# A change to a kernel

A Trainium2 kernel in raw Bass. Each change is traced through the code before it is run; then its result is given, and at the end why.

## The inputs

From the reference program:

~~~python
D_MODEL = 1024
BATCH = 1
SEQ = 256
DEPTH = 1
CHUNK = 64
N_HEADS_A = 16
HEAD_A = D_MODEL // N_HEADS_A
WIDTH_A = N_HEADS_A * HEAD_A
D_DECAY_LORA = 64
D_AAA_LORA = 64
D_GATE_LORA = 160
GN_EPS = 64e-5
SPLITS_A = (WIDTH_A, WIDTH_A, WIDTH_A, D_DECAY_LORA, D_AAA_LORA, D_GATE_LORA)
COLS_A = sum(SPLITS_A)
GMLP_CHUNK = 2 * CHUNK
N_GROUPS_B = 8
GROUP_B = 128
WIDTH_B = N_GROUPS_B * GROUP_B
LN_EPS = 1e-5
N_BRANCHES = 2
IN_COLS = COLS_A + 2 * WIDTH_B + N_BRANCHES * D_MODEL
N_EXPERTS = 32
TOP_K = 4
D_FF_EXPERT = D_MODEL
SWIGLU_LIMIT = 7.0
SWIGLU_ALPHA = 1.702
MOE_BLOCK = 128
RMS_EPS = 1e-5
kernel_name = "hybrid_rwkv7_gmlp_gated_moe_block"
_drawn_inputs = setup_inputs
def setup_inputs(seed: int = 0) -> dict:
    key = jax.random.key(seed)
    ks = jax.random.split(key, 32)
    L, D = DEPTH, D_MODEL
    f32 = jnp.float32
    def nrm(k, shape, scale):
        return jax.random.normal(k, shape, f32) * scale
    return {
        "x": jax.random.normal(ks[0], (BATCH, SEQ, D), f32),
        "norm1_g": 1.0 + nrm(ks[1], (L, D), 0.05),
        "w_in": nrm(ks[2], (L, D, IN_COLS), D ** -0.5),
        "b_gate": nrm(ks[3], (L, N_BRANCHES * D), 0.1),
        "time_mix": jax.random.uniform(ks[4], (L, COLS_A), f32),
        "w_decay_up": nrm(ks[5], (L, D_DECAY_LORA, WIDTH_A), D_DECAY_LORA ** -0.5),
        "w0": jax.random.uniform(ks[6], (L, WIDTH_A), f32, minval=-5.0, maxval=-1.0),
        "a_up": nrm(ks[7], (L, D_AAA_LORA, WIDTH_A), D_AAA_LORA ** -0.5),
        "a0": nrm(ks[8], (L, WIDTH_A), 0.1),
        "g_up": nrm(ks[9], (L, D_GATE_LORA, WIDTH_A), D_GATE_LORA ** -0.5),
        "k_k": 0.85 + nrm(ks[10], (L, WIDTH_A), 0.05),
        "k_a": 1.0 + nrm(ks[11], (L, WIDTH_A), 0.05),
        "r_k": nrm(ks[12], (L, WIDTH_A), 0.1),
        "gn_w": 1.0 + nrm(ks[13], (L, WIDTH_A), 0.05),
        "gn_b": nrm(ks[14], (L, WIDTH_A), 0.02),
        "ln_v_g": 1.0 + nrm(ks[15], (L, WIDTH_B), 0.05),
        "ln_v_b": nrm(ks[16], (L, WIDTH_B), 0.02),
        "w_spatial": nrm(ks[17], (L, N_GROUPS_B, GMLP_CHUNK, GMLP_CHUNK), GMLP_CHUNK ** -0.5),
        "b_spatial": 1.0 + nrm(ks[18], (L, N_GROUPS_B, GMLP_CHUNK), 0.1),
        "w_out": nrm(ks[19], (L, D, D), D ** -0.5),
        "norm2_g": 1.0 + nrm(ks[20], (L, D), 0.05),
        "w_router": nrm(ks[21], (L, D, N_EXPERTS), D ** -0.5),
        "b_router": nrm(ks[22], (L, N_EXPERTS), 0.01),
        "w_gate_up": nrm(ks[23], (L, N_EXPERTS, D, 2 * D_FF_EXPERT), D ** -0.5),
        "b_gate_up": nrm(ks[24], (L, N_EXPERTS, 2 * D_FF_EXPERT), 0.02),
        "w_down": nrm(ks[25], (L, N_EXPERTS, D_FF_EXPERT, D), D_FF_EXPERT ** -0.5),
        "b_down": nrm(ks[26], (L, N_EXPERTS, D), 0.02),
        "norm_f_g": 1.0 + nrm(ks[27], (D,), 0.05),
    }
def setup_inputs(seed=0):
    import zlib
    import numpy as np
    out = dict(_drawn_inputs(seed))
    spreads = {}
    factors = {'a0': 2.706, 'gn_b': 3.046, 'ln_v_b': 4.28, 'b_gate_up': 5.598, 'b_down': 6.461}
    for name, (base, spread) in spreads.items():
        noise = np.random.default_rng([zlib.crc32(name.encode()), seed]).standard_normal(out[name].shape)
        drawn = base * np.exp(spread * noise) if base else spread * noise
        out[name] = __import__('jax').numpy.asarray(drawn.astype(out[name].dtype))
    for name, factor in factors.items():
        out[name] = (out[name] * factor).astype(out[name].dtype)
    return out
~~~

## The kernel

This version passes the check below. Parts that the changes do not touch are left out, as marked.

~~~python
import numpy as np
import concourse.bass as bass
from concourse import mybir
from contextlib import ExitStack
T, D = 256, 1024
P = 128
KT = D // P
TB = T // P
HEADS, HD = 16, 64
CH = 64
NCH = T // CH
PAIRS = HEADS * NCH
# ... lines 13 to 17 left out
EXPERTS, TOPK = 32, 4
FF = D
SLOTS = 64
# ... lines 21 to 23 left out
VEC, VROWS = {}, 0
# ... lines 25 to 56 left out
def build(nc, cst, x, norm1_g, w_in, b_gate, time_mix, w_decay_up, w0, a_up, a0, g_up, k_k, k_a, r_k,
# ... lines 58 to 61 left out
    V, S, G, E = nc.vector, nc.scalar, nc.gpsimd, nc.tensor
    MUL, ADD, SUB = ALU.mult, ALU.add, ALU.subtract
    ctx = ExitStack()
    with ctx:
        KB = 1024
# ... lines 67 to 82 left out
        vec = keep.take("vec", VROWS + KT)
        dvec = keep.take("dvec", MIXES + KT)
        xacc = keep.take("xacc", TB * D)
        small = keep.take("small", 512)
# ... lines 87 to 101 left out
        FRONT = QREG + 2304
# ... lines 103 to 146 left out
        PIECE = 8 * FF
        HALF = D // 2
        SLOT_AT = [SREG, SREG + 32 * KB, FRONT + 29 * KB, VREG, WREG]
        RING = len(SLOT_AT)
        PIECES = EXPERTS * 3
# ... lines 152 to 155 left out
        oh = [m4.take(f"oh{b}", TB * 2 * SLOTS) for b in range(2)]
# ... lines 157 to 165 left out
        x2p = at("x2p", FRONT + 5888 + 2 * KB, TB * D)
# ... lines 167 to 171 left out
        nf = m4.take("nf", D)
        wr = at("wr", FRONT + 28 * KB, KT * EXPERTS)
        xT = [xacc[:, b * D:(b + 1) * D] for b in range(2)]
# ... lines 175 to 181 left out
        def C(name, rows=slice(0, P)):
            a, n = CST[name]
            return cs_[rows, a:a + n]
        def vcol(name, i=0):
            return vec[:, VEC[name][0] + i:VEC[name][0] + i + 1]
# ... lines 187 to 189 left out
        def bank(b, lo=0, n=512, parts=slice(0, P)):
            return ps[parts, 512 * b + lo:512 * b + lo + n]
        def sem(name):
            return ctx.enter_context(nc.semaphore(name))
        misc = [sem(f"misc_loaded{i}") for i in range(2)]
# ... lines 195 to 209 stand in the diff
        class Own:
            def __init__(self, eng):
                self.eng, self.n = eng, {}
            def __call__(self, name):
                self.n[name] = self.n.get(name, 0) + 1
# ... lines 215 to 270 left out
        def dec_at(b, first):
            return dec[b][:, :].rearrange("p (q t) -> p q t", q=NCH)[:, :, first:first + CH]
        def gu_piece(e, i):
            return i if e == 0 else 3 * e - 1 + i
        def dn_piece(e):
# ... lines 276 to 285 stand in the diff
            with eng.register("more_passes") as count:
                def read_count():
                    eng.wait_ge(sm["npass_ready"], 1)
                    eng.reg_load(count, npass[0:1, 0:1])
                one_pass(0, read_count)
                with eng.If_ne(count, 1):
                    last = eng.value_load(npass[0:1, 0:1], min_val=1, max_val=T // SLOTS)
                    with eng.Fori(1, last) as p:
                        one_pass(p)
        def after(p, e):
            return p * EXPERTS + e
        OUT_BANK, GU_BANK, DN_BANK, MISC_BANK = 0, 4, 6, 7
        LAST = EXPERTS - 1
        def at_place(e):
            return (GU_BANK, uc) if e == LAST else (DN_BANK, aT)
# ... lines 301 to 308 stand in the diff
            sp.dma_start(xacc[:, 0:D], x[0, 0:P, :]).then_inc(x_in, 16)
            sp.dma_start(xacc[:, D:2 * D], x[0, P:T, :]).then_inc(x_in, 16)
            sp.dma_start(cs_[:, :], cst).then_inc(misc[0], 16)
            sp.wait_ge(sm["zeroed"], 1)
            for name, src in (("w0", w0[0]), ("a0", a0[0]), ("k_k", k_k[0]), ("k_a", k_a[0]), ("r_k", r_k[0])):
                r = VEC[name][0]
                sp.dma_start(vrow[r:r + KT, :], src.rearrange("(r p) -> r p", p=P)).then_inc(sm["rows_in"], 16)
            for n, (c0, w) in enumerate(a_cols):
                if n >= 8:
                    sp.wait_ge(sm["proj_done"], n - 7)
                sp.dma_start(unit(n % 8).rearrange("p (k n) -> p k n", k=KT)[:, :, 0:w], w_in_v[:, :, c0:c0 + w]).then_inc(unit_sem("a", n), 16)
            for n in range(2):
                sp.wait_ge(sm["proj_done"], NA - 3 if n == 0 else NA)
                sp.dma_start(unit(4 - 4 * n, 4).rearrange("p (k n) -> p k n", k=KT), w_in_v[:, :, V0 + 512 * n:V0 + 512 * (n + 1)]).then_inc(unit_sem("v", n), 16)
            for j, c0 in enumerate(f_loads):
                if j < 4:
                    sp.wait_ge(sm["pv_done"], 2 * (j // 2) + 2)
                else:
                    sp.wait_ge(sm["f_done"], 2 * (j - 4) + 2)
                sp.dma_start(unit((2 * j + 4) % 8, 2).rearrange("p (k n) -> p k n", k=KT), w_in_v[:, :, c0:c0 + 2 * P]).then_inc(unit_sem("f", j), 16)
            def out_weights(*ks):
                for k in ks:
                    sp.wait_ge(sm["f_done"], 2 * (8 + k // 2) + 2)
                    sp.dma_start(unit((k + 4) % 8), w_out[0, k * P:(k + 1) * P, :]).then_inc(unit_sem("o", k), 16)
            gu_v = w_gate_up[0].rearrange("e (k p four) n -> e k p (four n)", p=P, four=4)
            dn_v = w_down[0].rearrange("e (p eight) n -> e p (eight n)", p=P, eight=8)
            pieces = [gu_v[0, 0], gu_v[0, 1]]
            for e in range(1, EXPERTS):
                pieces += [gu_v[e, 0], gu_v[e, 1], dn_v[e - 1]]
            pieces += [dn_v[EXPERTS - 1]]
# ... lines 339 to 346 stand in the diff
                    load(n, i * w, (i + 1) * w, part_full[n, i] if i else ring_full[slot_of(n)])
            out_weights(0, 1)
            sp.wait_ge(sm["y_done"], 2)
            load_part(0, 0)
            out_weights(2, 3, 4, 5)
            sp.wait_ge(sm["y_done"], 3)
            load_part(0, 1)
            out_weights(6, 7)
            sp.wait_ge(sm["gl_done"], KT)
            load_part(2, 0)
            sp.wait_ge(sm["y_done"], NCH)
            load_part(1, 0)
            load_part(1, 1)
# ... lines 360 to 379 stand in the diff
                            load_tail(n)
                        else:
                            load(n, 0, PIECE, ring_full[slot_of(n)])
            more_passes(sp, weights)
            sp.wait_ge(sm["fin_ready"], 2)
            sp.dma_start(out[0, 0:P, :], xacc[:, 0:D]).then_inc(sm["stored"], 16)
            sp.wait_ge(sm["fin_ready"], 4)
            sp.dma_start(out[0, P:T, HALF:D], xacc[:, D + HALF:2 * D]).then_inc(sm["stored"], 16)
            sp.wait_ge(sm["stored"], 32)
        @block.gpsimd
        def _(pool):
            nc.gpsimd.memset(vrow[0:VROWS, :], 0.0).then_inc(sm["zeroed"], 1)
            pool.wait_ge(sm["zeroed"], 1)
# ... lines 393 to 401 left out
            pool.dma_start(upw[0:LORA, :], w_decay_up[0]).then_inc(sm["upw_in"], 16)
            pool.dma_start(upw[LORA:P, :], a_up[0]).then_inc(sm["upw_in"], 16)
            pool.wait_ge(sm["up_done"], KT)
            pool.dma_start(bsp[:, :], b_spatial[0].rearrange("g i -> (g i)").partition_broadcast(P)).then_inc(sm["aff_in"], 16)
            pool.wait_ge(sm["feat_ready"], KT)
            pool.dma_start(wsr[:, :].rearrange("i (g j) -> i g j", g=GROUPS),
                           w_spatial[0].rearrange("g i j -> i g j")).then_inc(sm["ws_in"], 16)
            pool.dma_start(lng[:, :], ln_v_g[0].partition_broadcast(P)).then_inc(sm["aff_in"], 16)
            pool.dma_start(lnb[:, :], ln_v_b[0].partition_broadcast(P)).then_inc(sm["aff_in"], 16)
            pool.wait_ge(sm["x_st"], 16)
            pool.dma_start(gu1[:, :], g_up[0, 0:P, :]).then_inc(sm["gu_in"], 16)
            pool.dma_start(gu2[:, :], g_up[0, P:GLORA, :]).then_inc(sm["gu_in"], 16)
            pool.wait_ge(sm["sp_out"], GROUPS)
            pool.wait_ge(sm["x21_out"], 2)
            pool.dma_start(wr[:, :].rearrange("p (h j n) -> p h j n", h=2, j=4),
                           w_router[0].rearrange("(h p j) n -> p h j n", h=2, j=4)).then_inc(sm["late_in"], 16)
            pool.dma_start(br[:, :], b_router[0].partition_broadcast(P)).then_inc(sm["late_in"], 16)
            pool.dma_start(bd, b_down[0]).then_inc(sm["b_in"], 16)
# ... lines 420 to 426 stand in the diff
            own = Own(act)
            act.wait_ge(sm["zeroed"], 1)
            for name, src in (("mix_r", time_mix[0, 0:D]), ("mix_v", time_mix[0, 2 * D:3 * D]), ("b_ga", b_gate[0, 0:D]),
                              ("b_gb", b_gate[0, D:2 * D]), ("gn_w", gn_w[0]), ("gn_b", gn_b[0])):
                r = VEC[name][0]
                act.dma_start(vrow[r:r + KT, :], src.rearrange("(r p) -> r p", p=P)).then_inc(sm["rows_in"], 16)
            act.wait_ge(sm["eps_ready"], 1)
            act_(small[:, 63:64], small[:, 60:61], ACT.Sqrt).then_inc(sm["xrms"], 1)
            own("xrms")
            act.wait_ge(x_in, 32)
            for tb in range(TB):
                if tb:
                    act.wait_ge(sm["sumsq"], tb)
                act_(xj[:, :], xacc[:, tb * D:(tb + 1) * D], ACT.Square, accum_out=small[:, tb:tb + 1]).then_inc(sm["sumsq"], 1)
                own("sumsq")
            act.wait_ge(sm["sumsq"], 2)
            act.wait_ge(misc[0], 16)
            act_(small[:, 2:4], small[:, 0:2], ACT.Sqrt, scale=1.0 / D, bias=small[:, 60:61]).then_inc(sm["xrms"], 1)
            own("xrms")
            def unshifted(n, dst, rows=P):
                act.wait_ge(sm["proj_done"], n + 1)
# ... lines 448 to 450 left out
                act_(dst[r, :], proj_slot(n)[r, :], ACT.Identity, scale=dvec[r, m_:m_ + 1]).then_inc(sm["z_copied"], 1)
# ... lines 452 to 530 left out
            for hh in range(2):
                for k in range(2):
                    lo, l0 = HD * hh + 32 * k, 64 * hh + 32 * k
# ... lines 534 to 553 left out
            for hh in range(2):
                for k in range(2):
                    lo, l0 = HD * hh + 32 * k, 64 * hh + 32 * k
# ... lines 557 to 618 left out
            def last_slots_out(p):
                act.wait_ge(sm["pieces_read"], quarters_read(p, PIECES - 1))
                b, slots = dn_place(LAST)
                act_(slots[:, :], bank(b), ACT.Copy).then_inc(sm["ysl_out"], 1)
            def slots_out(p, e):
                act.wait_ge(sm["pieces_read"], quarters_read(p, dn_piece(e)))
                act_(ysl[:, :], bank(DN_BANK), ACT.Copy).then_inc(sm["ysl_out"], 1)
            def moe(p, read_count=None):
                if read_count is None:
                    last_slots_out(p - 1)
                for e in range(EXPERTS + 1):
                    if 2 <= e < EXPERTS:
                        slots_out(p, e - 2)
                    if e >= 1:
                        act.wait_ge(sm["oht_done"], after(p, e))
                        act_(oht[(e - 1) % 2][:, :], bank(MISC_BANK, 0, T), ACT.Copy).then_inc(sm["oht_out"], 1)
                        act.wait_ge(sm["at_done"], after(p, e))
                        b, turned = at_place(e - 1)
                        act_(turned[:, :], bank(b), ACT.Copy).then_inc(sm["at_out"], 1)
                    if e == EXPERTS:
                        slots_out(p, e - 2)
# ... lines 640 to 645 stand in the diff
                    if e == EXPERTS and read_count is not None:
                        read_count()
            more_passes(act, moe)
            act_(small[:, 63:64], small[:, 60:61], ACT.Sqrt).then_inc(sm["xrms"], 1)
            own("xrms")
            done = act.value_load(npass[0:1, 0:1], min_val=1, max_val=T // SLOTS)
            last_slots_out(done - 1)
            for tb in range(TB):
                act.wait_ge(sm["sc_done"], done * TB + tb)
                act_(x2p[:, 0:D], ps[:, 2 * tb * 512:(2 * tb + 2) * 512], ACT.Square, accum_out=small[:, 20 + tb:21 + tb]).then_inc(sm["sumsq"], 1)
                own("sumsq")
                act_(small[:, 22 + tb:23 + tb], small[:, 20 + tb:21 + tb], ACT.Sqrt, scale=1.0 / D, bias=small[:, 60:61]).then_inc(sm["xrms"], 1)
                own("xrms")
            act.wait_ge(sm["fin_ready"], 3)
            act.dma_start(out[0, P:T, 0:HALF], xacc[:, D:D + HALF]).then_inc(sm["third_stored"], 16)
            act.wait_ge(sm["third_stored"], 16)
        @block.vector
        def _(dve):
# ... lines 664 to 666 left out
            V.memset(small[:, 62:63], GN_EPS).then_inc(sm["eps_ready"], 1)
            own("eps_ready")
            for b in range(2):
                V.memset(dec[b][:, 0:NCH * (CH + 1):CH + 1], 1.0).then_inc(sm["ones_set"], 1)
            dve.wait_ge(sm["xrms"], 2)
            link(V.reciprocal(small[:, 4:6], small[:, 2:4]))
            for tb in range(TB):
                V.tensor_scalar(xn[:, tb * D:(tb + 1) * D], xacc[:, tb * D:(tb + 1) * D], small[:, 4 + tb:5 + tb], None, MUL).then_inc(sm["xn_ready"], 1)
            dve.wait_ge(sm["vec_ps"], 1)
            V.tensor_copy(vec[:, 0:VROWS], bank(4, 0, VROWS)).then_inc(sm["vec_ready"], 1)
            V.tensor_copy(vec[:, VROWS:VROWS + KT].rearrange("p (i r) -> p r i", r=4), bank(4, P, KT).rearrange("p (r i) -> p r i", r=4)).then_inc(sm["vec_ready"], 1)
# ... lines 678 to 690 left out
                V.scalar_tensor_tensor(dst[r, 1:T], proj_slot(n)[r, 0:T - 1], col[r, :], dst[r, 1:T], MUL, ADD).then_inc(sm["mixed"], 1)
# ... lines 692 to 695 left out
                V.tensor_scalar(nk[:, c * T:(c + 1) * T], bank(6, 0, T), 1e-24, None, ALU.max).then_inc(sm["nrm_out"], 1)
# ... lines 697 to 720 left out
                V.tensor_tensor(kp[:, :], zk[:, cols], kaff[b][:, :], MUL).then_inc(sm["kp_ready"], 1)
# ... lines 722 to 737 left out
                V.tensor_tensor(bf[b][:, 0:T], b0[:, :], inv[b][:, :], MUL).then_inc(sm["feat_ready"], 1)
# ... lines 739 to 765 left out
                    V.tensor_scalar(small[:, 324:326], small[:, 324:326], -1.0 / D, None, MUL).then_inc(sm["ln_mean"], 2)
# ... lines 767 to 770 left out
                V.tensor_tensor(v_, v_, lnb[:, :], ADD).then_inc(sm["vn_ready"], 1)
# ... lines 772 to 778 left out
                V.tensor_tensor(mb_v[:, g, :], mb_v[:, g, :], t1[:, 256 * (g % 2):256 * (g % 2) + T], MUL).then_inc(sm["sp_out"], 1)
            def gate_b(c):
                dve.wait_ge(sm["f_out"], tile_no("b", c) + 1)
                if ("s", c) in worked:
                    dve.wait_ge(sm["sp_out"], c + 1)
                V.tensor_tensor(mb_v[:, c, :], mb_v[:, c, :], sgb[c % 2][:, :], MUL).then_inc(sm["gb_used"], 1)
            def gate_a(c):
                dve.wait_ge(sm["f_out"], tile_no("a", c) + 1)
# ... lines 787 to 791 left out
                V.tensor_tensor(XM_v[:, c, :], XM_v[:, c, :], mb_v[:, c, :], ADD).then_inc(sm["gate_made"], 1)
# ... lines 793 to 808 left out
            V.tensor_copy(xw[96:128, :], ps[96:128, 4 * 512:6 * 512]).then_inc(sm["w1_out"], 1)
# ... lines 810 to 812 left out
            V.tensor_copy(GBs[64:96, :, 32:64], ps[64:96, 6 * 512:8 * 512].rearrange("p (s n) -> p s n", s=SYS)).then_inc(sm["x21_out"], 1)
# ... lines 814 to 824 left out
                    V.tensor_tensor(by_c(new[:, :]), by_c(bank(6)), pl, MUL).then_inc(sm["s_out"], 1)
                else:
                    link(V.tensor_tensor(new[:, :], bank(6), old[:, :], ADD))
                    V.tensor_tensor(by_c(new[:, :]), by_c(new[:, :]), pl, MUL).then_inc(sm["s_out"], 1)
# ... lines 829 to 831 left out
                V.tensor_tensor(yn[q][:, :], yn[q][:, :], rd[:, :], MUL).then_inc(sm["yn_ready"], 1)
# ... lines 833 to 838 left out
                V.tensor_tensor(x_, x_, y_, ADD).then_inc(sm["m_ready"], cs.stop - cs.start)
            FRONT_C, REST_C = slice(0, 4), slice(4, KT)
            for q in range(NCH):
# ... lines 842 to 845 left out
                dve.wait_ge(sm["u_done"], q + 1)
                V.tensor_copy(ub[:, :], bank(5)).then_inc(sm["u_out"], 1)
                if q == NCH - 2:
                    dve.wait_ge(sm["ga_ready"], 4)
# ... lines 850 to 859 left out
            dve.wait_ge(sm["ga_ready"], KT)
            merged(0, REST_C)
            merged(1, REST_C)
            dve.wait_ge(sm["y_done"], NCH)
            dve.wait_ge(sm["ysq_out"], NCH)
            link(V.tensor_tensor(by_c(t1[:, :]), by_c(bank(7)), GA_v[:, :, token_cols(last)], MUL))
            merged(2, slice(0, KT))
            dve.wait_ge(sm["rd_ready"], NCH)
            link(V.tensor_tensor(t1[:, :], rd[:, :], t1[:, :], MUL))
            V.tensor_tensor(XM_v[:, :, token_cols(last)], XM_v[:, :, token_cols(last)], by_c(t1[:, :]), ADD).then_inc(sm["m_ready"], KT)
# ... lines 870 to 877 stand in the diff
                V.tensor_scalar(small[:, 26 + tb:27 + tb], small[:, 20 + 2 * tb:21 + 2 * tb], 1.0 / D, RMS_EPS, MUL, ADD).then_inc(sm["ss_ready"], 1)
            def inverse_rms(tb):
                dve.wait_ge(sm["xrms"], 3 + tb)
                link(V.reciprocal(small[:, 24 + tb:25 + tb], small[:, 28 + tb:29 + tb]))
            def top4(tb):
                e_ = slice(tb * EXPERTS, (tb + 1) * EXPERTS)
                m8, i8, f8 = mx[:, 8 * tb:8 * tb + 8], ix[:, 8 * tb:8 * tb + 8], ixf[:, 8 * tb:8 * tb + 8]
                dve.wait_ge(sm["lg_done"], tb + 1)
# ... lines 886 to 897 stand in the diff
                dve.wait_ge(sm["pos_done"], tb + 1)
                link(V.scalar_tensor_tensor(posm[:, e_], bank(6, 64 + tb * EXPERTS, EXPERTS), 1.0, mask[:, e_], ADD, MUL))
            def gates(tb):
                e_ = slice(tb * EXPERTS, (tb + 1) * EXPERTS)
                dve.wait_ge(sm["e_out"], tb + 1)
                link(V.tensor_tensor(el[:, e_], el[:, e_], mask[:, e_], MUL))
                link(V.tensor_reduce(small[:, 32 + tb:33 + tb], el[:, e_], AX.X, ADD))
                link(V.reciprocal(small[:, 34 + tb:35 + tb], small[:, 32 + tb:33 + tb]))
                V.tensor_scalar(gate[:, e_], el[:, e_], small[:, 34 + tb:35 + tb], None, MUL).then_inc(sm["gate_ready"], 1)
            def slots_of(pair, tb):
# ... lines 908 to 913 left out
                last.then_inc(sm["oh_ready"], 1)
            def passes():
                link(V.reduce_max(small[:, 40:41], bank(MISC_BANK, 0, EXPERTS), AX.X))
                link(V.tensor_scalar(small[:, 41:42], small[:, 40:41], SLOTS + 0.5, 1.0, ALU.is_gt, ADD))
                for k in range(2, T // SLOTS):
                    link(V.scalar_tensor_tensor(small[:, 41:42], small[:, 40:41], k * SLOTS + 0.5, small[:, 41:42], ALU.is_gt, ADD))
                V.tensor_copy(npass[:, 0:1], small[:, 41:42]).then_inc(sm["npass_ready"], 1)
            mT_v = mT[:, :].rearrange("p (k t) -> p k t", k=KT)
            by_k = lambda a: a.rearrange("p (k t) -> p k t", t=2 * SLOTS)
            x2(0, 0)
            x2(0, 1)
            half_mean(0)
            inverse_rms(0)
# ... lines 927 to 935 stand in the diff
            positions(0)
            slots_of(0, 0)
            inverse_rms(1)
            top4(1)
            positions(1)
            slots_of(0, 1)
            def gathered(p, pair, half, b):
                dve.wait_ge(sm["ga_done"], p * EXPERTS + 2 * pair + half + 1)
# ... lines 944 to 949 stand in the diff
                    last = V.tensor_scalar(og[e % 2][:, tb * P:(tb + 1) * P], C("iota_slot"), posm[:, i:i + 1], gate[:, i:i + 1],
                                           ALU.is_equal, MUL)
                last.then_inc(sm["og_ready"], 1)
            def moe(p, read_count=None):
                if read_count is None:
                    dve.wait_ge(sm["ga_done"], after(p, 0))
                    dve.wait_ge(sm["oht_done"], after(p, 0))
                    V.tensor_scalar(posm[:, :], posm[:, :], float(-SLOTS), None, ADD).then_inc(sm["pos_moved"], 1)
# ... lines 958 to 966 stand in the diff
                for e in range(EXPERTS):
                    pair = e // 2 + 1
                    if e >= 2:
                        dve.wait_ge(sm["oht_done"], after(p, e - 1))
                    weighted_slots(e)
                    if pair < EXPERTS // 2:
                        if e % 2 == 0:
                            if pair >= 2:
                                dve.wait_ge(sm["ga_done"], p * EXPERTS + 2 * pair - 2)
                            for tb in range(TB):
# ... lines 977 to 980 left out
                    if e == 2 and read_count is not None:
                        dve.wait_ge(sm["pos_done"], 3)
                        passes()
                    dve.wait_ge(sm["pieces_read"], quarters_read(p, gu_piece(e, 1)))
                    pairs = ps[:, GU_BANK * 512:(GU_BANK + 2) * 512].rearrange("p (f two) -> p two f", two=2)
                    V.tensor_scalar(gc[:, :], pairs[:, 0, :], LIMIT, None, ALU.min).then_inc(sm["gc_ready"], 1)
                    V.tensor_scalar(uc[:, :], pairs[:, 1, :], LIMIT, -LIMIT, ALU.min, ALU.max).then_inc(sm["gu_read"], 1)
                    dve.wait_ge(sm["gu_read"], after(p, e + 1))
                    V.scalar_tensor_tensor(uc[:, :], uc[:, :], 1.0, gc[:, :], ADD, MUL).then_inc(sm["ug_ready"], 1)
                    dve.wait_ge(sm["ug_ready"], after(p, e + 1))
                    dve.wait_ge(sm["sig_done"], after(p, e + 1))
                    by_row = lambda t: t[:, :].rearrange("q (p r) -> q p r", r=4)
                    V.tensor_tensor(acts[:, :].rearrange("q (r p) -> q p r", r=4), by_row(uc), by_row(sgm), MUL).then_inc(sm["act_ready"], 1)
# ... lines 994 to 1000 stand in the diff
                for half in range(2):
                    c_ = slice(tb * D + HALF * half, tb * D + HALF * (half + 1))
                    V.scalar_tensor_tensor(xacc[:, c_], bank(2 * tb + half), small[:, 24 + tb:25 + tb], nf[:, HALF * half:HALF * (half + 1)], MUL, MUL).then_inc(sm["fin_ready"], 1)
        @block.tensor
        def _(pe):
            mm, tr = E.matmul, E.transpose
            ident = C("ident")
            hv = hT[:, :].rearrange("p (k t) -> p k t", k=KT)
            pe.wait_ge(misc[0], 16)
            for tb in range(TB):
                pe.wait_ge(sm["xn_ready"], tb + 1)
                for k in range(KT):
                    last = tr(ps[:, tb * 1024 + k * P:tb * 1024 + (k + 1) * P], xn[:, tb * D + k * P:tb * D + (k + 1) * P], ident)
                last.then_inc(sm["h_ps"], 1)
            pe.wait_ge(misc[1], 16 * 5)
            pe.wait_ge(sm["rows_in"], 16 * 11)
# ... lines 1017 to 1019 left out
            last.then_inc(sm["vec_ps"], 1)
            pe.wait_ge(sm["h_ready"], 2)
# ... lines 1022 to 1244 left out
            def variances(q):
                pe.wait_ge(sm["ysq_out"], q + 1)
                if q:
                    pe.wait_ge(sm["gn_log"], q)
                else:
                    pe.wait_ge(sm["sp_out"], GROUPS)
                mm(bank(3), C("headones"), ysq[:, :], start=True, stop=True).then_inc(sm["var_done"], 1)
# ... lines 1252 to 1261 left out
            def project_out(tb, half_, ks):
                for k in ks:
                    if tb == 0 and half_ == 0:
                        if k == 0:
                            pe.wait_ge(sm["f_out"], NF)
                            pe.wait_ge(sm["m_ready"], KT)
                        elif k == 4:
                            pe.wait_ge(sm["m_ready"], 2 * KT)
                        pe.wait_ge(unit_sem("o", k), unit_filled("o", k))
                    elif tb:
                        pe.wait_ge(sm["m_ready"], KT * NCH)
                    last = mm(bank(2 * tb + half_), XM_v[:, k, tb * P:(tb + 1) * P], unit((k + 4) % 8)[:, 512 * half_:512 * half_ + 512], start=k == 0, stop=k == KT - 1, skip_group_check=True)
# ... lines 1274 to 1280 stand in the diff
                if q == 0:
                    at_once(state_of_values(q))
                elif q < last_chunk:
                    at_once(rows_of_state(q), state_of_values(q))
                else:
# ... lines 1286 to 1308 left out
            def turn_x2(tb, half):
                pe.wait_ge(sm["o_out"], 2 * tb + half + 1)
                if tb:
                    pe.wait_ge(sm["mT_ready"], 1)
                for k in range(4 * half, 4 * half + 4):
                    last = tr(ps[:, 4 * 512 + k * P:4 * 512 + (k + 1) * P], x2p[:, tb * D + k * P:tb * D + (k + 1) * P], ident)
                last.then_inc(sm["x2_ps"], 1)
            def logits(tb):
                pe.wait_ge(sm["mT_ready"], tb + 1)
                pe.wait_ge(sm["wr_ready"], 1)
                o = bank(6 + tb, 0, EXPERTS)
                for k in range(KT):
                    if tb and k == 4:
                        pe.wait_ge(sm["mT_rest"], 1)
                    last = mm(o, mv[:, k, tb * P:(tb + 1) * P], wr[:, k * EXPERTS:(k + 1) * EXPERTS], start=k == 0, stop=k == KT - 1)
                last.then_inc(sm["lg_done"], 1)
            def residual(tb):
                pe.wait_ge(sm["o_out"], 2 * tb + 2)
                for half in range(2):
                    mm(bank(OUT_BANK + 2 * tb + half), ident, x2p[:, tb * D + HALF * half:tb * D + HALF * (half + 1)].rearrange("q (j p) -> q p j", j=4), start=False, stop=False, skip_group_check=True)
            project_out(1, 0, range(0, 4))
# ... lines 1330 to 1338 stand in the diff
                    mm(bank(MISC_BANK, tb * P, P, slice(64, 96)), gate[:, tb * EXPERTS:(tb + 1) * EXPERTS], ident, start=True, stop=True).then_inc(sm["gt_ps"], 1)
            def down_bias():
                pe.wait_ge(sm["gt_ready"], 1)
                for tb in range(TB):
                    for half in range(2):
                        mm(bank(OUT_BANK + 2 * tb + half), gt[64:96, tb * P:(tb + 1) * P], bd[:, HALF * half:HALF * (half + 1)], start=False, stop=False, skip_group_check=True)
            m0, m1_ = mask[:, 0:EXPERTS], mask[:, EXPERTS:2 * EXPERTS]
            turn_x2(1, 0)
            pe.wait_ge(sm["mask_ready"], 1)
            mm(bank(6, 64, EXPERTS), C("before"), m0, start=True, stop=True)
            mm(bank(6, 96, EXPERTS), C("ones"), m0, start=True, stop=False, skip_group_check=True).then_inc(sm["pos_done"], 1)
            turn_x2(1, 1)
            logits(1)
            def last_positions():
                pe.wait_ge(sm["mask_ready"], 2)
                mm(bank(6, 96, EXPERTS), C("before"), m1_, start=False, stop=True, skip_group_check=True).then_inc(sm["pos_done"], 1)
            def gather(pair, k, b, tbs):
                for tb in tbs:
                    last = mm(bank(b, (k % 4) * 2 * SLOTS, 2 * SLOTS), x2p[:, tb * D + k * P:tb * D + (k + 1) * P], oh[pair % 2][:, tb * 2 * SLOTS:(tb + 1) * 2 * SLOTS],
# ... lines 1358 to 1363 stand in the diff
                    pe.wait_ge(ring_full[slot_of(n)], 16 * fill_of(p, n))
                elif k % 2 == 0 and n in TAIL_PARTS:
                    pe.wait_ge(part_full[n, 1], 16 * (p + 1))
                x_ = xT[e // 2 % 2][:, (2 * k + e % 2) * SLOTS:(2 * k + e % 2 + 1) * SLOTS]
                for q in range(2):
                    w = ring[slot_of(n)][:, r0 + D * q:r0 + D * (q + 1)].rearrange("p (m h c) -> p m h c", h=2, c=8)
                    for half in range(2):
                        last = mm(bank(GU_BANK + q, 0, 512, slice(64 * half, 64 * half + 64)), x_, w[:, :, half, :],
                                  start=k == 0, stop=k == KT - 1, skip_group_check=True)
                last.then_inc(sm["pieces_read"], 1)
# ... lines 1374 to 1379 left out
            def down(p, e, quarters=range(4)):
                pe.wait_ge(sm["at_out"], after(p, e + 1))
# ... lines 1382 to 1384 left out
                for quarter in quarters:
                    part, first = divmod(quarter * TAIL_PARTS.get(n, 1), 4)
                    if quarter == 0:
                        pe.wait_ge(ring_full[slot_of(n)], 16 * fill_of(p, n))
# ... lines 1389 to 1403 left out
            def turn_acts(p, e):
                pe.wait_ge(sm["act_ready"], after(p, e + 1))
                if 0 < e < LAST:
                    pe.wait_ge(sm["ysl_out"], after(p, e))
# ... lines 1408 to 1411 left out
            def scatter(p, e, tbs=range(TB)):
                pe.wait_ge(sm["ysl_out"], after(p, e + 1))
                pe.wait_ge(sm["oht_out"], after(p, e + 1))
                slots = dn_place(e)[1]
                for tb in tbs:
# ... lines 1417 to 1419 left out
                    if e == LAST:
                        last.then_inc(sm["sc_done"], 1)
            pe.sem_inc(sm["sc_done"], 1)
            def moe(p, read_count=None):
                first_pass = read_count is not None
                xt_of = lambda pair, half: p * EXPERTS + 2 * pair + half + 1
                if not first_pass:
                    pe.wait_ge(sm["ysl_out"], after(p, 0))
                    pe.wait_ge(sm["oht_out"], after(p, 0))
                for tb in range(TB):
# ... lines 1430 to 1447 stand in the diff
                            for k_ in range(4):
                                gather(pair, k_, MISC_BANK, range(TB))
                        if k == 2:
                            if first_pass and e == 0:
                                pe.wait_ge(sm["b_in"], 16 * 3)
                            bias(e)
                            if e:
                                if e % 2 == 0:
                                    pe.wait_ge(sm["xt_out"], xt_of(e // 2, 1))
                                elif gathering:
                                    pe.wait_ge(sm["xt_out"], xt_of(pair, 0))
# ... lines 1459 to 1462 left out
                        if gathering and k == 5:
                            pe.wait_ge(sm["oht_out"], after(p, e))
                            for k_ in range(4, KT):
                                gather(pair, k_, MISC_BANK, range(TB))
                        if first_pass and e == 2 and k == 0:
                            pe.wait_ge(sm["xt_out"], xt_of(1, 1))
                            mm(bank(MISC_BANK, 0, EXPERTS), C("ones"), m0, start=True, stop=False)
                            mm(bank(MISC_BANK, 0, EXPERTS), C("ones"), m1_, start=False, stop=True).then_inc(sm["pos_done"], 1)
                        if first_pass and e == 2 and k == 1:
                            pe.wait_ge(sm["npass_ready"], 1)
                        if first_pass and e == WHOLE and k == 4:
                            pe.wait_ge(sm["oht_out"], after(p, e))
                            gate_rows()
                            residual(0)
# ... lines 1477 to 1482 stand in the diff
                token_rows(p, LAST)
                turn_acts(p, LAST)
                down(p, LAST - 1, range(2, 4))
                if first_pass:
                    read_count()
# ... lines 1488 to 1506 left out
~~~

## The check

Each version is built for the chip and then run in the instruction-level simulator with its race detector on. The run must end, and the outputs must be finite and agree with the reference within bounds. A version can fail by a data race, a semaphore race, a deadlock, NaN or inf, wrong values, a read of memory that it has not written, or a refusal by the build. The simulator fills memory that was never written with NaN and refuses most reads of bytes that still belong to an earlier tile.

## Change 1, to the kernel above

~~~diff
--- before.py
+++ after.py
@@ -195,15 +195,15 @@
         x_in = sem("x_in")
         wa_full = [sem(f"wa_full{i}") for i in range(8)]
         names = ("act_ready aff_in at_done at_out b0_ready b_in bk_out bonus_done bv_ready csum_ready dec_ready dvec_ready e_out "
-                 "eps_ready f_done f_out feat_ready fin_ready ga_done ga_ready gate_made gate_ready gb_used gc_ready gl_done "
-                 "gn_log gram_done gram_out gt_ps gt_ready gu_in gu_read h_ps h_ready kaff_ready kp_ready kr_ready lanes_done "
-                 "lanes_ld lanes_st late_in lg_done ln_mean ln_root ln_var lo_act mT_ready mT_rest m_ready mask_ready mixed "
-                 "neg_max nf_in npass_ready nrm_done nrm_log nrm_out o_out og_ready oh_ready oht_done oht_out ones_set out_done "
-                 "pieces_read plast_out pos_done pos_moved proj_done pv_done q_ready r_done r_out rd_ready rk_done rn_ready "
-                 "rows_in s_done s_out sc_done sig_done sk_done sp_done sp_out sq_ready ss_ready stored sumsq third_stored "
-                 "tr_done u_done u_out ug_ready up_done up_sig upw_in v_out var_done vc_done vc_out vec_ps vec_ready vn_ready "
-                 "w1_done w1_out wo_half wr_ready ws_in wst_ps wst_ready x1_ready x21_done x21_out x2_ps x_st xn_ready xrms "
-                 "xt_in xt_out y_done y_out yk_done yn_ready ysl_out ysq_out z_copied zeroed ").split()
+                 "eps_ready f_done f_out feat_ready fin_ready ga_done ga_half ga_ready gate_made gate_ready gb_used gc_ready "
+                 "gl_done gn_log gram_done gram_out gt_ps gt_ready gu_in gu_read h_ps h_ready kaff_ready kp_ready kr_ready "
+                 "lanes_done lanes_ld lanes_st late_in lg_done ln_mean ln_root ln_var lo_act mT_ready mT_rest m_ready mask_ready "
+                 "mixed neg_max nf_in nf_ps nf_spread npass_ready nrm_done nrm_log nrm_out o_out og_ready oh_ready oht_done "
+                 "oht_out ones_set out_done pieces_read plast_out pos_done pos_moved proj_done pv_done q_ready r_done r_out "
+                 "rd_ready rk_done rn_ready rows_in s_done s_out sc_done sig_done sk_done sp_done sp_out sq_ready ss_ready "
+                 "stored sumsq third_stored tr_done u_done u_out ug_ready up_done up_sig upw_in v_out var_done vc_done vc_out "
+                 "vec_ps vec_ready vn_ready w1_done w1_out wo_read wr_ready ws_in wst_ps wst_ready x1_ready x21_done x21_out "
+                 "x2_ps x_st xn_ready xrms xt_half xt_in xt_out y_done y_out yk_done yn_ready ysl_out ysq_out z_copied zeroed ").split()
         sm = {n: sem(n) for n in names}
         ring_full = [sem(f"ring_full{i}") for i in range(RING)]
         part_full = {(n, i): sem(f"part_full{i}_of_{n}") for n, parts in TAIL_PARTS.items() for i in range(1, parts)}
@@ -276,10 +276,14 @@
             return 3 * e + 4 if e < EXPERTS - 1 else PIECES - 1
         def slot_of(n):
             return n % RING
-        def fills(n):
-            return 4 if n == RING else 2 if n < 2 * RING else 1
+        def eighths(n):
+            if n == RING - 1:
+                return (4, 8), (0, 2), (2, 4)
+            if n == RING:
+                return (0, 2), (2, 4), (4, 6), (6, 8)
+            return ((0, 4), (4, 8)) if n < 2 * RING else ((0, 8),)
         def fill_of(p, n):
-            return p * sum(fills(m) for m in range(slot_of(n), PIECES, RING)) + sum(fills(m) for m in range(slot_of(n), n + 1, RING))
+            return p * sum(len(eighths(m)) for m in range(slot_of(n), PIECES, RING)) + sum(len(eighths(m)) for m in range(slot_of(n), n + 1, RING))
         def quarters_read(p, n, quarters=4):
             return 4 * (p * PIECES + n) + quarters
         def more_passes(eng, one_pass):
@@ -301,8 +305,8 @@
         def dn_place(e):
             return (GU_BANK + 1, sgm) if e == LAST else (DN_BANK, ysl)
         WHOLE = 16
-        def first_banks(p):
-            return (OUT_BANK + 2, OUT_BANK + 3) if isinstance(p, int) else (MISC_BANK, DN_BANK)
+        SPREAD = (18, 20)
+        FIRST_BANKS = (OUT_BANK + 2, OUT_BANK + 3, OUT_BANK, OUT_BANK + 1)
         @block.sync
         def _(sp):
             w_in_v = w_in[0].rearrange("(k p) n -> p k n", p=P)
@@ -339,8 +343,9 @@
             assert len(pieces) == PIECES
             def load(n, lo, hi, full):
                 sp.dma_start(ring[slot_of(n)][:, lo:hi], pieces[n][:, lo:hi]).then_inc(full, 16)
-            def load_part(n, i, parts=2):
-                load(n, i * PIECE // parts, (i + 1) * PIECE // parts, ring_full[slot_of(n)])
+            def load_part(n, i):
+                lo, hi = eighths(n)[i]
+                load(n, lo * PIECE // 8, hi * PIECE // 8, ring_full[slot_of(n)])
             def load_tail(n):
                 w = PIECE // TAIL_PARTS[n]
                 for i in range(TAIL_PARTS[n]):
@@ -360,20 +365,22 @@
             load_part(3, 0)
             sp.wait_ge(sm["m_ready"], KT * NCH)
             load_part(2, 1)
-            sp.wait_ge(sm["wo_half"], 1)
+            sp.wait_ge(sm["wo_read"], 1)
+            load_part(4, 0)
+            sp.wait_ge(sm["wo_read"], 2)
             load_part(4, 1)
             sp.wait_ge(sm["out_done"], 2 * TB)
             load_part(3, 1)
-            load_part(4, 0)
+            load_part(4, 2)
             def weights(p, read_count=None):
                 for n in range(RING if read_count is not None else 0, PIECES):
                     if read_count is not None and n == PIECES // 2:
                         read_count()
                     reader = (p, n - RING) if n >= RING else (p - 1, max(range(n, PIECES, RING)))
                     if n < 2 * RING:
-                        for i in range(fills(n)):
-                            sp.wait_ge(sm["pieces_read"], quarters_read(*reader, 4 * (i + 1) // fills(n)))
-                            load_part(n, i, fills(n))
+                        for i, (lo, hi) in enumerate(eighths(n)):
+                            sp.wait_ge(sm["pieces_read"], quarters_read(*reader, hi // 2))
+                            load_part(n, i)
                     else:
                         sp.wait_ge(sm["pieces_read"], quarters_read(*reader))
                         if n in TAIL_PARTS:
@@ -420,7 +427,7 @@
             for q in range(2):
                 pool.dma_start(bgu[32 * q:32 * q + 32, :], b_gate_up[0, :, D * q:D * (q + 1)]).then_inc(sm["b_in"], 16)
             pool.wait_ge(sm["lg_done"], TB)
-            pool.dma_start(nf[:, :], norm_f_g.partition_broadcast(P)).then_inc(sm["nf_in"], 16)
+            pool.dma_start(nf[0:1, :], norm_f_g.rearrange("(o n) -> o n", o=1)).then_inc(sm["nf_in"], 16)
         @block.scalar
         def _(act):
             act_ = S.activation
@@ -640,6 +647,10 @@
                     if e == WHOLE and read_count is not None:
                         act.wait_ge(sm["gt_ps"], TB)
                         act_(gt[64:96, :], bank(MISC_BANK, 0, T, slice(64, 96)), ACT.Copy).then_inc(sm["gt_ready"], 1)
+                    if e in SPREAD and read_count is not None:
+                        half = SPREAD.index(e)
+                        act.wait_ge(sm["nf_ps"], half + 1)
+                        act_(nf[:, HALF * half:HALF * (half + 1)], bank(MISC_BANK), ACT.Copy).then_inc(sm["nf_spread"], 1)
                     if e < EXPERTS:
                         act.wait_ge(sm["gc_ready"], after(p, e + 1))
                         act_(sgm[:, :], gc[:, :], ACT.Sigmoid, scale=ALPHA).then_inc(sm["sig_done"], 1)
@@ -870,8 +881,8 @@
             def x2(tb, half):
                 dve.wait_ge(sm["out_done"], 2 * tb + half + 1)
                 c_ = slice(tb * D + HALF * half, tb * D + HALF * (half + 1))
-                by_feature = lambda a: a.rearrange("q (p j) -> q p j", j=4)
-                V.tensor_tensor(x2p[:, c_].rearrange("q (j p) -> q p j", j=4), by_feature(xacc[:, c_]), by_feature(bank(2 * tb + half)), ADD).then_inc(sm["o_out"], 1)
+                by_feature = lambda a: a.rearrange("q (p j) -> q j p", j=4)
+                V.tensor_tensor(x2p[:, c_].rearrange("q (j p) -> q j p", j=4), by_feature(xacc[:, c_]), by_feature(bank(2 * tb + half)), ADD).then_inc(sm["o_out"], 1)
                 own("o_out")
             def half_mean(tb):
                 dve.wait_ge(sm["sumsq"], 2 + 2 * tb + 1)
@@ -886,12 +897,12 @@
                 link(V.scalar_tensor_tensor(lg[:, e_], bank(6 + tb, 0, EXPERTS), small[:, 24 + tb:25 + tb], br[:, :], MUL, ADD))
                 link(V.max(m8, lg[:, e_]))
                 link(V.max_index(i8, m8, lg[:, e_]))
-                V.tensor_scalar(small[:, 30 + tb:31 + tb], m8[:, 0:1], -1.0, None, MUL).then_inc(sm["neg_max"], 1)
                 link(V.tensor_copy(f8, i8))
                 pk = picked[:, :].rearrange("p (e k) -> p e k", k=TOPK)
                 link(V.tensor_tensor(pk, C("iota_exp").unsqueeze(2).to_broadcast([P, EXPERTS, TOPK]),
                                      f8[:, 0:TOPK].unsqueeze(1).to_broadcast([P, EXPERTS, TOPK]), ALU.is_equal))
                 V.tensor_reduce(mask[:, e_], pk, AX.X, ADD).then_inc(sm["mask_ready"], 1)
+                V.tensor_scalar(small[:, 30 + tb:31 + tb], m8[:, 0:1], -1.0, None, MUL).then_inc(sm["neg_max"], 1)
                 own("mask_ready")
             def positions(tb):
                 e_ = slice(tb * EXPERTS, (tb + 1) * EXPERTS)
@@ -927,9 +938,9 @@
             dve.wait_ge(sm["late_in"], 32)
             V.tensor_tensor(wr[:, :].rearrange("p (k n) -> p k n", k=KT), wr[:, :].rearrange("p (k n) -> p k n", k=KT),
                             vec[:, VROWS:VROWS + KT].unsqueeze(2).to_broadcast([P, KT, EXPERTS]), MUL).then_inc(sm["wr_ready"], 1)
+            top4(0)
             x2(1, 0)
             half_mean(1)
-            top4(0)
             x2(1, 1)
             dve.wait_ge(sm["x2_ps"], 4)
             V.tensor_copy(mT_v[:, 4:8, P:T], bank(5).rearrange("p (k t) -> p k t", k=4)).then_inc(sm["mT_rest"], 1)
@@ -944,6 +955,14 @@
                 r = VROWS + 4 * half
                 V.tensor_tensor(by_k(xT[pair % 2])[:, 4 * half:4 * half + 4, :], by_k(bank(b)),
                                 vec[:, r:r + 4].unsqueeze(2).to_broadcast([P, 4, 2 * SLOTS]), MUL).then_inc(sm["xt_out"], 1)
+            def first_gathered(k):
+                if k % 4:
+                    dve.wait_ge(sm["ga_done"], k // 4 + 1)
+                else:
+                    dve.wait_ge(sm["ga_half"], k // 4 + 1)
+                r = VROWS + k
+                V.tensor_tensor(by_k(xT[0])[:, k:k + 2, :], bank(FIRST_BANKS[k // 2], 0, T).rearrange("p (k t) -> p k t", k=2),
+                                vec[:, r:r + 2].unsqueeze(2).to_broadcast([P, 2, 2 * SLOTS]), MUL).then_inc(sm["xt_out" if k % 4 else "xt_half"], 1)
             def weighted_slots(e):
                 for tb in range(TB):
                     i = tb * EXPERTS + e
@@ -958,9 +977,12 @@
                     dve.wait_ge(sm["pos_moved"], p)
                     slots_of(0, 0)
                     slots_of(0, 1)
-                gathered(p, 0, 0, first_banks(p)[0])
-                gathered(p, 0, 1, first_banks(p)[1])
-                if read_count is not None:
+                if read_count is None:
+                    gathered(p, 0, 0, MISC_BANK)
+                    gathered(p, 0, 1, DN_BANK)
+                else:
+                    for k in range(0, KT, 2):
+                        first_gathered(k)
                     gates(0)
                     gates(1)
                     dve.wait_ge(sm["gate_ready"], 2)
@@ -994,7 +1016,7 @@
                 if read_count is not None:
                     read_count()
             more_passes(dve, moe)
-            dve.wait_ge(sm["nf_in"], 16)
+            dve.wait_ge(sm["nf_spread"], 2)
             for tb in range(TB):
                 dve.wait_ge(sm["xrms"], 6 + tb)
                 link(V.reciprocal(small[:, 24 + tb:25 + tb], small[:, 22 + tb:23 + tb]))
@@ -1274,7 +1296,7 @@
                 if KT - 1 in ks:
                     last.then_inc(sm["out_done"], 1)
                 elif tb and half_:
-                    last.then_inc(sm["wo_half"], 1)
+                    last.then_inc(sm["wo_read"], 1)
             last_chunk = NCH - 1
             at_once(rows_of_values(0))
             for q in range(NCH):
@@ -1330,9 +1352,11 @@
             turn_x2(0, 0)
             turn_x2(0, 1)
             project_out(1, 1, range(0, 4))
-            project_out(1, 0, range(4, KT))
+            project_out(1, 0, range(4, 6))
+            project_out(1, 1, range(4, 6))
             logits(0)
-            project_out(1, 1, range(4, KT))
+            project_out(1, 0, range(6, KT))
+            project_out(1, 1, range(6, KT))
             def gate_rows():
                 pe.wait_ge(sm["gate_ready"], 2)
                 for tb in range(TB):
@@ -1358,6 +1382,11 @@
                               start=tb == 0 and k % 4 == 0, stop=tb == TB - 1, skip_group_check=True)
                 if k % 4 == 3 and TB - 1 in tbs:
                     last.then_inc(sm["ga_done"], 1)
+            def first_gather(k, tb):
+                last = mm(bank(FIRST_BANKS[k // 2], k % 2 * 2 * SLOTS, 2 * SLOTS), x2p[:, tb * D + k * P:tb * D + (k + 1) * P], oh[0][:, tb * 2 * SLOTS:(tb + 1) * 2 * SLOTS],
+                          start=tb == 0 and k % 2 == 0, stop=tb == TB - 1, skip_group_check=True)
+                if k % 2 and tb == TB - 1:
+                    last.then_inc(sm["ga_done" if k % 4 == 3 else "ga_half"], 1)
             def gate_up(p, e, k):
                 n, r0 = gu_piece(e, k // 4), 2 * D * (k % 4)
                 if k % 4 == 0:
@@ -1430,18 +1459,30 @@
                     if first_pass and tb:
                         last_positions()
                     pe.wait_ge(sm["oh_ready"], p * EXPERTS + tb + 1)
-                    for k in range(KT):
-                        gather(0, k, first_banks(p)[k // 4], [tb])
+                    for k in range(4 if first_pass and tb else KT):
+                        if first_pass:
+                            first_gather(k, tb)
+                        else:
+                            gather(0, k, DN_BANK if k // 4 else MISC_BANK, [tb])
                 for e in range(EXPERTS):
                     pair = e // 2 + 1
+                    if first_pass and e == 1:
+                        pe.wait_ge(sm["oh_ready"], xt_of(pair, 1))
+                        for k_ in range(4):
+                            gather(pair, k_, MISC_BANK, range(TB))
                     if e or not first_pass:
                         pe.wait_ge(sm["gu_read"], after(p, e))
                     for k in range(KT):
-                        if e % 2 == 0 and k % 4 == 0:
+                        if first_pass and e == 0 and k % 2 == 0:
+                            pe.wait_ge(sm["xt_out" if k % 4 else "xt_half"], k // 4 + 1)
+                        elif e % 2 == 0 and k % 4 == 0:
                             pe.wait_ge(sm["xt_out"], xt_of(e // 2, k // 4))
                         gate_up(p, e, k)
+                        if first_pass and e == 0 and k < 2:
+                            first_gather(4 + 2 * k, 1)
+                            first_gather(5 + 2 * k, 1)
                         gathering = e % 2 and pair < EXPERTS // 2
-                        if gathering and k == 0:
+                        if gathering and k == 0 and not (first_pass and e == 1):
                             pe.wait_ge(sm["oh_ready"], xt_of(pair, 1))
                             if e > 1:
                                 pe.wait_ge(sm["oht_out"], after(p, e - 1))
@@ -1477,6 +1518,13 @@
                             residual(1)
                         if first_pass and e == WHOLE and k == 6:
                             down_bias()
+                        if first_pass and e in SPREAD and k == 4:
+                            half = SPREAD.index(e)
+                            pe.wait_ge(sm["oht_out"], after(p, e))
+                            pe.wait_ge(sm["nf_in"], 16)
+                            mm(bank(MISC_BANK), C("ones", slice(0, 1)), nf[0:1, HALF * half:HALF * (half + 1)], start=True, stop=True).then_inc(sm["nf_ps"], 1)
+                        if first_pass and e in SPREAD and k == 6:
+                            pe.wait_ge(sm["nf_spread"], SPREAD.index(e) + 1)
                     if 0 < e < LAST:
                         down(p, e - 1)
                 down(p, LAST - 1, range(0, 2))
~~~

### Trace

**Step 1. The diff in order.**
- Names: adds `ga_half`, `nf_ps`, `nf_spread`, `xt_half`; `wo_half` becomes `wo_read`.
- `fills` becomes `eighths`; piece 4 has three parts. `fill_of` uses `len(eighths(m))`.
- `first_banks` is replaced by `FIRST_BANKS` = banks 2, 3, 0, 1; `SPREAD = (18, 20)`.
- SP: `load_part` works by eighths; piece 4 loads in three steps behind `wo_read` 1, `wo_read` 2 and `out_done` 4; later loads wait on `hi // 2` quarters.
- Pool: `nf` is loaded into row 0 only.
- ACT: copies bank 7 into halves of `nf` at e = 18, 20.
- DVE: `x2` iterates j before p; `neg_max` follows `mask_ready`; `top4(0)` precedes `x2(1, 0)`; `first_gathered` is new; the end waits on `nf_spread`.
- PE: `project_out` is split at k = 6; `first_gather` is new; the e = 1 gather is earlier; the ones-matmul spreads `nf`.

**Step 2. Output weights against piece 4.** `PIECE = 8 * FF` gives 8192 columns, so an eighth is 1024 columns, one unit wide. Weight k stands in `unit((k + 4) % 8)`: k 0..3 in units 4..7, k 4,5 in units 0,1, k 6,7 in units 2,3. Part (4,8) overwrites k 0..3. Its last reader is `project_out(1, 1, range(0, 4))`, which gives `wo_read` = 1. Part (0,2) overwrites k 4,5; `project_out(1, 1, range(4, 6))` is the last reader and gives 2. Does the tb = 1, half 0 call increment too? The branch needs `tb and half_`, so it does not. Part (2,4) overwrites k 6,7 and waits for `out_done` = 4, given by the last call. MATMULs complete in program order, so each value covers the earlier readers.

**Step 3. Fill counts.** Slot 4: piece 4 makes 3 fills, so `down` waits for 48; SP issues parts 0, 1, 2, which is 48 in all. Piece 9 adds 2, giving 80, and its first part waits for two quarters of piece 4, which follow the wait for 48. Slot 0: 2 for piece 0, 4 for piece 5, hence 96 at piece 5. For piece 5 the quarter thresholds are 1, 2, 3, 4, and for two-part pieces 2, 4, as before. In a later pass piece 4 waits on the reader's quarters 4, then 1, then 2: a stronger wait first, with all eight eighths loaded. The reader is piece 94, `down` of expert 30, which finishes before the pass ends. No cycle there.

**Step 4. DVE and PE around the router.** Can `top4(0)` before `x2(1, 0)` lock? It needs `lg_done` 1. PE reaches `logits(0)` after projections that need weights, `f_out` and `m_ready`, and after `turn_x2(0, 0)` and `turn_x2(0, 1)`, which need `o_out` 1 and 2, given by DVE before `top4(0)`. `logits(0)` needs `wr_ready`, issued by DVE just before `top4(0)`, and `mT_ready` 1. The `mT_ready` producer is not in DVE's printed sequence and is in left-out lines; a printed wait tying it to `o_out` 3 is absent. After `logits(0)` PE gives `out_done` 3 and 4, DVE runs `x2(1, 0)`, and `turn_x2(1, 0)` gets `o_out` 3. `half_mean(1)` wants the ACT square of that half. PE then waits for `mask_ready` 1, already given. The printed part closes; ACT's order there is unseen.

**Step 5. `neg_max` moved.** It reads `m8`, whose producer is linked, and its own increment still follows the write. `own("mask_ready")` counts only `mask_ready`, once per call. `x2`: destination element j*128+p still receives source element 4p+j; only traversal changes.

**Step 6. First gather, banks.** Are banks 0..3 free? `oh_ready` 1 comes from `slots_of(0, 0)`, after `x2` has read all four and `own("o_out")` waited on each. k = 0,1 go to bank 2, columns 0..127 and 128..255; k = 2,3 to bank 3; 4,5 to bank 0; 6,7 to bank 1. `start` is set for tb 0, even k only. The odd k finds its bits cleared and overwrites; tb 1 adds. That matches the rule in the Trainium skill's PSUM page that `first_mm` clears the whole bank's bits on the quadrants that the matmul writes, here all of them. tb 0 runs k 0..7, tb 1 runs k 0..3, and e = 0 adds (4,5) after k = 0 and (6,7) after k = 1: all eight accumulate.

**Step 7. First gather, semaphores.** PE gives `ga_half` 1 (k=1), `ga_done` 1 (k=3), `ga_half` 2 (k=5), `ga_done` 2 (k=7). DVE waits in the order `ga_half` 1, `ga_done` 1, `ga_half` 2, `ga_done` 2, and gives `xt_half` 1, `xt_out` 1, `xt_half` 2, `xt_out` 2. PE waits for these at k = 0, 2, 4, 6. Does k = 0 wait for something that comes after it? `xt_half` 1 needs only `ga_half` 1, issued before the expert loop. `xt_out` 1 needs `ga_done` 1, likewise. `xt_half` 2 needs the gathers issued after k = 0. No cycle. Every DVE read of a bank follows that bank's last matmul, so no bank conflict. Totals leave `ga_done` = 2 and `xt_out` = 2, so `xt_of(1, 0)` = 3 still fits. `xt_half` covers k and k+1, the columns that `gate_up` reads.

**Step 8. Banks 0 and 1 used later as output.** They now hold gather sums where projection output stood. The scatter's `start` flag is in left-out lines. Banks 2 and 3 already held gather sums before the change and received the same scatter loop, and `residual` adds x2 for both token blocks. The scatter follows `xt_out` 2 on PE, so DVE has read the banks.

**Step 9. Early gather at e = 1.** It waits for `oh_ready` = 4. DVE's e = 0 slot work, partly left out, stands before the wait on `gu_piece(0, 1)` and needs nothing from PE's e = 1. Bank 7's prior content, `logits(1)`, was read in `top4(1)`, before those slots. The later copy is skipped for exactly this case, so `ga_done` reaches 3 once. Later passes keep banks 7 and 6 on both sides.

**Step 10. Spreading `nf`.** The operands are ones [1,128] and `nf[0:1, 512]`, both from partition 0; output is 512 fp32, one bank. PE waits for `nf_in` 16. ACT writes half 0, row 0 included, after `nf_ps` 1; the second matmul reads columns 512..1023, untouched. Is bank 7 free at e = 18, k = 4? Gathers run at odd e; the second half's read is covered by `xt_out` at k = 2, and `oht_out` `after(p, e)` covers the row copy. The next gather is at e = 19, behind `nf_spread` waited at k = 6. Could ACT stall on `at_done` before the copy? At e = 16 `gt_ready` stands behind the same `at_done`, and PE waits for it at k = 6 too, so the pattern is met. DVE reads `nf` after `nf_spread` 2.

**Step 11. Weighing.** The riskiest new access is `first_gather` into banks 0 and 1, closed by `oh_ready` 1 after `own("o_out")` and by `xt_out` 2 before reuse. The residual doubt is ACT's unseen order before `mT_ready` 1, which could lock with `top4(0)` if it squares tb 1 first. No printed line yields a fault, so a pass is forecast.

Verdict before the run: it passes the check (chance of passing: 84 in 100).

### Result

The version passed the check. It also gave the right result on a Trainium2 chip.

## Why change 1 passed

A near version deadlocked:

~~~text
DeadlockException: Deadlock detected!
simulate(): machine quiescent with 25 timeline(s) still parked — deadlock:
  core 0 I-12245: parked on SemWait { wait: SyncWait { sync_type: semaphore, id: 96, ant_name: Some("barrier_Pool_Activation_PE_DVE_SP_gather"), wait_mode: sem_ge_imm, wait_value: Some(4), wait_reg: None }, receive_overhead_ns: 8 }
  core 0 I-1927: parked on SemWait { wait: SyncWait { sync_type: semaphore, id: 165, ant_name: Some("nf_ps"), wait_mode: sem_ge_imm, wait_value: Some(2), wait_reg: None }, receive_overhead_ns: 8 }
[cut]
~~~

From that version to this one:

~~~diff
--- before.py
+++ after.py
@@ -306,5 +306,5 @@
             return (GU_BANK + 1, sgm) if e == LAST else (DN_BANK, ysl)
         WHOLE = 16
-        SPREAD = (20, 18)
+        SPREAD = (18, 20)
         FIRST_BANKS = (OUT_BANK + 2, OUT_BANK + 3, OUT_BANK, OUT_BANK + 1)
         @block.sync
@@ -1522,9 +1522,8 @@
                             half = SPREAD.index(e)
                             pe.wait_ge(sm["oht_out"], after(p, e))
-                            if half == 1:
-                                pe.wait_ge(sm["nf_in"], 16)
-                            else:
-                                pe.wait_ge(sm["nf_spread"], 1)
+                            pe.wait_ge(sm["nf_in"], 16)
                             mm(bank(MISC_BANK), C("ones", slice(0, 1)), nf[0:1, HALF * half:HALF * (half + 1)], start=True, stop=True).then_inc(sm["nf_ps"], 1)
+                        if first_pass and e in SPREAD and k == 6:
+                            pe.wait_ge(sm["nf_spread"], SPREAD.index(e) + 1)
                     if 0 < e < LAST:
                         down(p, e - 1)
~~~

The risk is the spread of `nf`: ACT and PE wait on counters for values that come from `SPREAD.index(e)` (DVE waits for the fixed total of 2), but those counters rise in order of e. ACT waits for `act.wait_ge(sm["nf_ps"], half + 1)`, and PE raises `nf_ps` once per visited expert. `SPREAD = (18, 20)` makes the two orders agree: e = 18 is half 0 and needs 1, e = 20 is half 1 and needs 2.

In the near version `SPREAD = (20, 18)` gives half 1 at e = 18. PE has then raised `nf_ps` only to 1, while ACT waits for 2. The message shows exactly this: `I-1927` parked on `nf_ps` with value 2. The second increment stands at e = 20 on PE. ACT's sigmoid for e = 18 comes after the parked wait, so `sig_done`, then DVE's `act_ready`, then PE's `turn_acts` are likely stopped before it. The rule comes from the code and the message: a counted wait must not need an increment that lies behind the waiter.

This version also holds bank 7 until the copy is out, by the `nf_spread` wait at k = 6. Without it, the only counter of ACT's that the gather at e = 19 waits for at k = 0 is `oht_out` at 18, which ACT issues before its `nf` copy. What that omission alone would do was not run.

The trace in hindsight. The forecast was right. Step 10 decided it: PE's increment, ACT's copy "after `nf_ps` 1", and the `nf_spread` wait before the gather at e = 19. It did not spell out that `SPREAD` must rise with e. Recounts agree: 48 and 80 for slot 4, 96 for piece 5, `oh_ready` 4 at e = 1, `ga_done` and `xt_out` 2 after the first gather. Step 2's match of units to slot 4, step 4's `mT_ready` producer and step 8's scatter flag rest on left-out lines. Step 10's `at_done` argument rests on likeness to e = 16. The result settles the ACT order doubt for this version: no deadlock arose, and the chip's result was right.

To carry over. Where a wait value is computed from an index into a tuple while the semaphore counts loop visits, run each visit by hand and check that the tuple's order is the loop's order. Also check that a shared PSUM bank's last reader is waited for before its next writer.
